# A change to a kernel

A Trainium2 kernel in Tile for eight cores. Each change is traced through the code before it is run; then its result is given, and at the end why.

## The inputs

From the reference program:

~~~python
D_MODEL = 1024
BATCH = 1
SEQ = 512
DEPTH = 1
MEM_LEN = 256
SSM_WIDTH = 512
SSM_GROUP = 16
SSM_GROUPS = SSM_WIDTH // SSM_GROUP
SSM_STATE = 64
SSM_DT_MIN = 1e-3
SSM_DT_MAX = 1e-1
SSM_EIG_CLIP = -1e-4
N_HEADS = 16
N_KV_HEADS = 4
HEAD_DIM = 64
GQA_GROUP = N_HEADS // N_KV_HEADS
CMP_BLOCK = 32
CMP_STRIDE = 16
CMP_HIDDEN = 256
SLC_BLOCK = 64
SLC_TOP_N = 8
WINDOW = 512
Q_BLOCK = 64
SEL_BIG = 1e9
X_HEADS = 4
X_HEAD_DIM = D_MODEL // X_HEADS
D_FF = 256 * ((8 * D_MODEL + 3 * 256 - 1) // (3 * 256))
DEEPNORM_ALPHA = (2.0 * DEPTH) ** 0.25
DEEPNORM_BETA = (8.0 * DEPTH) ** -0.25
LN_EPS = 1e-5
Q_WIDTH = N_HEADS * HEAD_DIM
KV_WIDTH = 2 * N_KV_HEADS * HEAD_DIM
IN_SPLITS = (SSM_WIDTH, Q_WIDTH, KV_WIDTH, KV_WIDTH, KV_WIDTH, 3 * N_HEADS, 2 * D_MODEL)
IN_WIDTH = sum(IN_SPLITS)
kernel_name = "hybrid_s5_nsa_deepnorm_layer"
~~~

The reference program's inputs, by name, type and shape, before any split over the cores:

~~~text
x: bfloat16 [1, 512, 1024]
mem: bfloat16 [1, 256, 1024]
ln_emb_g: bfloat16 [1024]
ln_emb_b: bfloat16 [1024]
w_in: bfloat16 [1, 1024, 5168]
ssm_a_re: bfloat16 [1, 32, 64]
ssm_a_im: bfloat16 [1, 32, 64]
ssm_b_re: bfloat16 [1, 32, 64, 16]
ssm_b_im: bfloat16 [1, 32, 64, 16]
ssm_c_re: bfloat16 [1, 32, 16, 64]
ssm_c_im: bfloat16 [1, 32, 16, 64]
ssm_d: bfloat16 [1, 512]
ssm_log_dt: bfloat16 [1, 32]
ssm_w_glu: bfloat16 [1, 512, 512]
ssm_b_glu: bfloat16 [1, 512]
ssm_w_out: bfloat16 [1, 512, 1024]
cmp_pos: bfloat16 [1, 2, 32, 64]
cmp_w1: bfloat16 [1, 2, 2048, 256]
cmp_b1: bfloat16 [1, 2, 256]
cmp_w2: bfloat16 [1, 2, 256, 64]
nsa_w_out: bfloat16 [1, 1024, 1024]
w_out: bfloat16 [1, 1024, 1024]
ln1_g: bfloat16 [1, 1024]
ln1_b: bfloat16 [1, 1024]
xattn_w_q: bfloat16 [1, 1024, 1024]
xattn_w_kv: bfloat16 [1, 1024, 2048]
xattn_w_o: bfloat16 [1, 1024, 1024]
ln2_g: bfloat16 [1, 1024]
ln2_b: bfloat16 [1, 1024]
ffn_w_in: bfloat16 [1, 1024, 5632]
ffn_w_out: bfloat16 [1, 2816, 1024]
ln3_g: bfloat16 [1, 1024]
ln3_b: bfloat16 [1, 1024]
~~~

## The kernel

This version passes the check below. Parts that the changes do not touch are left out, as marked.

~~~python
import contextlib
import math
import numpy as np
import ml_dtypes
from concourse import mybir, bass
BF = mybir.dt.bfloat16
F32 = mybir.dt.float32
ACT = mybir.ActivationFunctionType
ALU = mybir.AluOpType
AX = mybir.AxisListType.X
G8 = [list(range(8))]
AXES = ("core_a", "core_b", "hbm")
ALPHA = 2.0 ** 0.25
EPS = 1e-5
NEG = -1e30
MAGIC = 12582912.0
GC = 0.7978845608028654
def input_shard_spec():
    return {
        "x": (None, AXES, None),
        "ssm_a_re": (None, AXES, None),
        "ssm_a_im": (None, AXES, None),
# ... lines 23 to 30 left out
def _hilo(v):
    hi = np.float32(v).astype(ml_dtypes.bfloat16).astype(np.float32)
    lo = (np.float32(v) - hi).astype(ml_dtypes.bfloat16).astype(np.float32)
    return hi, lo
def _pack(cols, dt):
    off, arr, o = {}, [], 0
    for k, v in cols.items():
        off[k] = (o, v.shape[1])
        arr.append(v)
        o += v.shape[1]
    return np.concatenate(arr, 1).astype(dt), off
def _tables():
# ... lines 43 to 47 left out
    for nm, s in (("a8", 8 * ALPHA), ("a1", ALPHA)):
# ... lines 49 to 55 left out
    end = n[None, None, :] * 16 + 31
# ... lines 57 to 59 left out
    f["eps1"] = np.tile(np.array([[0.0, EPS]], np.float32), (128, 1))
    f["eps64"] = np.tile(np.array([[0.0, 64 * EPS]], np.float32), (128, 1))
# ... lines 62 to 79 left out
def kernel(tc, ins, outs):
# ... lines 81 to 87 left out
    kr_d = nc.inline_tensor(kr_np, "tab_kr")
    kc_d = nc.inline_tensor(kc_np, "tab_kc")
    V, S, P, T, SY = nc.vector, nc.scalar, nc.gpsimd, nc.tensor, nc.sync
    SYNC = mybir.DependencyInfo(mybir.DependencyClass.Sync, mybir.DependencyReason.DATA)
    with (
        tc.tile_pool(name="sb", bufs=1) as sb,
        tc.tile_pool(name="wk", bufs=2) as wk,
        tc.tile_pool(name="ps", bufs=4, space=bass.MemoryType.PSUM) as ps,
    ):
        def bank(name, tag="bank", bufs=4):
            return ps.tile([128, 512], F32, tag=tag, name=name, bufs=bufs)
        def bankb(name, tag="bank", bufs=4):
            return ps.tile([128, 1024], BF, tag=tag, name=name, bufs=bufs)
        phase = contextlib.ExitStack()
        early = phase.enter_context(tc.tile_pool(name="early", bufs=1))
        ew = phase.enter_context(tc.tile_pool(name="ew", bufs=2))
        def sbt(shape, dt, name):
            return sb.tile(shape, dt, name=name)
        def et(shape, dt, name, **kw):
            return early.tile(shape, dt, name=name, **kw)
        def bcast(o, i, pattern, kind):
            with tc.collective(replica_groups=G8, shared_outs=[o], sems=1) as cc:
                (r,) = cc.sems
                inc = cc.remote_dma_broadcast_einops(o, i, remote_sem=r, **{kind: pattern})
                cc.wait_inc(r, inc, acquire=[o])
        def ld(o, i, after=None, eng=None):
            d = (eng or SY).dma_start(out=o, in_=i)
            if after is not None:
                tc.add_manual_dep(d.ins, after.ins.name, SYNC, reason="load order")
            return d
        pid = SY.partition_id()
        kvh = pid // 2
        par = pid % 2
        xs = sbt([128, 512], BF, "xs")
        ld(xs[0:64, :], ins["x"][0, :, 0:512])
# ... lines 123 to 127 left out
        c2 = sbt([128, c2_np.shape[1]], BF, "c2")
        def cbm(k):
            if k in c1o:
                return c1[:, c1o[k][0]:c1o[k][0] + 128]
            return c2[:, c2o[k][0]:c2o[k][0] + 128]
        def cfm(k):
            o, n = fo[k]
            return cf[:, o:o + n]
        ident = cbm("ident")
# ... lines 137 to 139 left out
        w_in = ins["w_in"][0].rearrange("(k p) c -> p k c", p=128)
# ... lines 141 to 143 left out
        for j, nm in enumerate(("ssm_a_re", "ssm_a_im")):
# ... lines 145 to 151 left out
        ka = et([68, 2, 512], BF, "ka")
# ... lines 153 to 161 left out
        for j, base in enumerate((2048, 2560)):
            ld(wv[:, :, j * 64:j * 64 + 64], w_in[:, :, bass.ds(base + 256 + kvh * 64, 64)])
        ld(wv[:, :, 128:134], w_in[:, :, bass.ds(3072 + pid * 6, 6)])
        qa = et([68, 2, 512], BF, "qa")
        ld(qa[64:68], q_d[bass.ds(pid, 1)].rearrange("o r h t -> (o r) h t"))
        for j in range(2):
            ld(sC[:, j], ins[("ssm_c_re", "ssm_c_im")[j]][0].rearrange("g c n -> (g c) n"))
        def ln_norm(src, eps, o):
            n = o.name
            st = wk.tile([128, 6], F32, tag="ln_st", name="st_" + n)
            V.bn_stats(out=st[:], in_=src)
            mv = wk.tile([128, 2], F32, tag="ln_mv", name="mv_" + n)
            V.bn_aggr(out=mv[:], in_=st[:])
            V.scalar_tensor_tensor(out=mv[:, 1:2], in0=mv[:, 0:1], scalar=mv[:, 0:1], in1=mv[:, 1:2], op0=ALU.mult, op1=ALU.add)
            pp = bank("lnp_" + n)
            T.matmul(pp[:, 0:2], lhsT=cfm("pair"), rhs=mv[:], start=True, stop=True)
            ms = wk.tile([128, 2], F32, tag="ln_ms", name="ms_" + n)
            V.tensor_tensor(out=ms[:], in0=pp[:, 0:2], in1=cfm(eps), op=ALU.add)
            var = wk.tile([128, 1], F32, tag="ln_var", name="var_" + n)
            V.scalar_tensor_tensor(out=var[:], in0=ms[:, 0:1], scalar=ms[:, 0:1], in1=ms[:, 1:2], op0=ALU.mult, op1=ALU.subtract, reverse1=True)
            rs = wk.tile([128, 1], F32, tag="ln_rs", name="rs_" + n)
            P.tensor_tensor(out=rs[:], in0=var[:], in1=cfm("nhalf"), op=ALU.pow)
            for c in range(2):
                V.tensor_scalar(out=o[:, c * 256:c * 256 + 256], in0=src[:, c * 256:c * 256 + 256], scalar1=ms[:, 0:1], scalar2=rs[:],
                                op0=ALU.subtract, op1=ALU.mult)
        def ln_to_T(src, eps, gv, bv, o, nm):
            hn = wk.tile([128, 512], BF, tag="ln_hn", name="hn_" + nm)
            ln_norm(src, eps, hn[:])
            last = []
            for c in range(2):
                pt = bankb(f"lnt{c}_" + nm)
                for j2 in range(2):
                    j = c * 2 + j2
                    T.transpose(pt[:, j2 * 128:j2 * 128 + 128], hn[:, j * 128:j * 128 + 128], ident)
                for j2 in range(2):
                    j = c * 2 + j2
                    V.tensor_scalar(out=o[:, j, :], in0=pt[:, j2 * 128:j2 * 128 + 64], scalar1=gv[:, j:j + 1], scalar2=bv[:, j:j + 1],
                                    op0=ALU.mult, op1=ALU.add)
                    a = S.activation(o[:, 4 + j, :], pt[:, j2 * 128 + 64:j2 * 128 + 128], ACT.Identity, scale=gv[:, 4 + j:5 + j], bias=bv[:, 4 + j:5 + j])
            return a
        pve = bankb("vecE")
        T.transpose(pve[:, 0:16], vre[:], ident[0:16, 0:16])
        veE = sbt([128, 16], F32, "veE")
        V.tensor_copy(out=veE[:], in_=pve[:, 0:16])
        hT0 = sbt([128, 8, 64], BF, "hT0")
        go = ln_to_T(xs[:], "eps1", veE[:, 0:8], veE[:, 8:16], hT0[:], "e")
        hA = et([128, 8, 512], BF, "hA")
        bcast(hA[:], hT0[:], "R p k t -> S p k (R t)", "repeat")
# ... lines 210 to 213 left out
        vrow = sbt([40, 128], BF, "vrow")
        vo = {}
        r0 = 0
        for nm in ("ln1_g", "ln1_b", "ln2_g", "ln2_b"):
# ... lines 218 to 228 left out
        pos_nat = et([64, 64], BF, "pos_nat")
# ... lines 230 to 240 left out
        for j in range(2):
            ld(wxk[:, j], w_xkv[:, :, bass.ds(j * 1024 + kvh * 256, 256)], go)
        wxq = et([128, 8, 256], BF, "wxq")
        ld(wxq[:], ins["xattn_w_q"][0].rearrange("(k p) c -> p k c", p=128)[:, :, bass.ds(kvh * 256, 256)], go)
        wxo = et([128, 2, 1024], BF, "wxo")
        for j in range(2):
            ld(wxo[:, j, :], ins["xattn_w_o"][0, bass.ds(kvh * 256 + j * 128, 128), :], go)
        wm = et([128, 8, 2, 128], BF, "wm")
        for j in range(2):
            ld(wm[:, :, j, :], w_in[:, :, bass.ds(3120 + j * 1024 + pid * 128, 128)], go)
        def loadw(nm, kt, n, parts, after):
            t = sbt([128, kt, n], BF, "w_" + nm)
            src = ins[nm][0].rearrange("(k p) c -> p k c", p=128)
            st = kt // parts
            for i in range(parts):
                ld(t[:, i * st:(i + 1) * st, :], src[:, i * st:(i + 1) * st, :], after)
            return t
        wglu = loadw("ssm_w_glu", 4, 512, 1, go)
        wso = loadw("ssm_w_out", 4, 1024, 2, go)
        wno = loadw("nsa_w_out", 8, 1024, 4, go)
        wo = loadw("w_out", 8, 1024, 4, go)
        pt_ = bank("tpos", tag="py", bufs=1)
        T.matmul(pt_[:], lhsT=cbm("ones")[64:66, :], rhs=ka[64:66, 0, :], start=True, stop=True)
        dt_ = et([128, 2], F32, "dt_")
        d_ = S.activation(dt_[:], ldt[:], ACT.Exp)
        tc.add_manual_dep(d_.ins, go.ins.name, SYNC, reason="after the first norm")
        lre = et([128, 2], F32, "lre")
        V.tensor_scalar(out=lre[:], in0=sA[:, 0, :], scalar1=-1e-4, scalar2=None, op0=ALU.min)
        aim = et([128, 2], F32, "aim")
        V.tensor_copy(out=aim[:], in_=sA[:, 1, :])
        xr = et([128, 2], F32, "xr")
        V.tensor_tensor(out=xr[:], in0=lre[:], in1=dt_[:], op=ALU.mult)
# ... lines 273 to 275 left out
        V.tensor_tensor(out=th[:], in0=aim[:], in1=dt_[:], op=ALU.mult)
        kk = et([128, 2], F32, "kk")
        V.tensor_scalar(out=kk[:], in0=th[:], scalar1=1.0 / (2 * math.pi), scalar2=MAGIC, op0=ALU.mult, op1=ALU.add)
        V.tensor_scalar(out=kk[:], in0=kk[:], scalar1=-MAGIC, scalar2=None, op0=ALU.add)
        nu = et([128, 2], F32, "nu")
        V.scalar_tensor_tensor(out=nu[:], in0=kk[:], scalar=-6.28125, in1=th[:], op0=ALU.mult, op1=ALU.add)
        V.scalar_tensor_tensor(out=nu[:], in0=kk[:], scalar=-(2 * math.pi - 6.28125), in1=nu[:], op0=ALU.mult, op1=ALU.add)
        V.tensor_scalar(out=nu[:], in0=nu[:], scalar1=1.0 / (2 * math.pi), scalar2=None, op0=ALU.mult)
        sc = et([128, 2, 2, 512], BF, "sc")
        SCL = 6.283185
        for tr in range(2):
            for st in range(2):
                y1 = ew.tile([128, 512], F32, tag="ssm_tmp", name=f"twy{tr}{st}", bufs=4)
                S.activation(y1[:], pt_[:], ACT.Identity, scale=nu[:, st:st + 1], bias=cfm("quarter") if tr else 0.0)
                k1 = ew.tile([128, 512], F32, tag="ssm_tmp", name=f"twk{tr}{st}", bufs=4)
                V.tensor_scalar(out=k1[:], in0=y1[:], scalar1=MAGIC, scalar2=-MAGIC, op0=ALU.add, op1=ALU.add)
                V.tensor_tensor(out=y1[:], in0=y1[:], in1=k1[:], op=ALU.subtract)
                S.activation(sc[:, tr, st, :], y1[:], ACT.Sin, scale=SCL)
        s1 = et([128, 2], F32, "s1")
        S.activation(s1[:], nu[:], ACT.Sin, scale=SCL)
        sh = et([128, 2], F32, "sh")
        S.activation(sh[:], nu[:], ACT.Sin, scale=SCL / 2)
        f_ = et([128, 2, 2], F32, "f_")
        nr = et([128, 2], F32, "nr")
# ... lines 300 to 303 left out
        V.tensor_tensor(out=t0[:], in0=sh[:], in1=sh[:], op=ALU.mult)
        V.scalar_tensor_tensor(out=t0[:], in0=t0[:], scalar=-2.0, in1=mag[:], op0=ALU.mult, op1=ALU.mult)
        V.scalar_tensor_tensor(out=nr[:], in0=mag[:], scalar=-1.0, in1=t0[:], op0=ALU.add, op1=ALU.add)
        V.tensor_tensor(out=li[:], in0=mag[:], in1=s1[:], op=ALU.mult)
        V.tensor_tensor(out=t0[:], in0=lre[:], in1=lre[:], op=ALU.mult)
        V.tensor_tensor(out=t1[:], in0=aim[:], in1=aim[:], op=ALU.mult)
        V.tensor_tensor(out=dn[:], in0=t0[:], in1=t1[:], op=ALU.add)
        V.reciprocal(out=dn[:], in_=dn[:])
        V.tensor_tensor(out=t0[:], in0=nr[:], in1=lre[:], op=ALU.mult)
        V.tensor_tensor(out=t1[:], in0=li[:], in1=aim[:], op=ALU.mult)
        V.tensor_tensor(out=t0[:], in0=t0[:], in1=t1[:], op=ALU.add)
        V.tensor_tensor(out=f_[:, 0], in0=t0[:], in1=dn[:], op=ALU.mult)
        V.tensor_tensor(out=t0[:], in0=li[:], in1=lre[:], op=ALU.mult)
        V.tensor_tensor(out=t1[:], in0=nr[:], in1=aim[:], op=ALU.mult)
        V.tensor_tensor(out=t0[:], in0=t0[:], in1=t1[:], op=ALU.subtract)
        V.tensor_tensor(out=f_[:, 1], in0=t0[:], in1=dn[:], op=ALU.mult)
        def proj(w, m, name, **kw):
            p = bank(name, **kw)
            for k in range(8):
                T.matmul(p[0:m, :], lhsT=w(k), rhs=hA[:, k, :], start=k == 0, stop=k == 7)
            return p
        pq = proj(lambda k: wq[:, k, :], 128, "pq")
        S.activation(qa[0:64, 0, :], pq[0:64, :], ACT.Copy, scale=0.125)
        V.tensor_scalar(out=qa[0:64, 1, :], in0=pq[64:128, :], scalar1=0.125, scalar2=None, op0=ALU.mult)
        pk = proj(lambda k: wkk[:, k, :], 128, "pk")
        S.copy(ka[0:64, 0, :], pk[0:64, :])
        V.tensor_copy(out=ka[0:64, 1, :], in_=pk[64:128, :])
        pu = proj(lambda k: wu[:, k, :], 64, "pu")
        uT = et([64, 512], BF, "uT")
        S.copy(uT[:], pu[0:64, :])
        bbT = et([64, 2, 2, 128], BF, "bbT")
        fr = f_[:, 0].unsqueeze(2).to_broadcast([128, 2, 16])
# ... lines 336 to 349 left out
        V.tensor_copy(out=bbT[:].rearrange("p a b c -> p (a b c)"), in_=pB[0:64, 0:512])
# ... lines 351 to 353 left out
        for ri in range(2):
            ck = et([64, 4, 64], BF, f"cblk_{ri}")
            cdep = V.tensor_tensor(out=ck[:], in0=sC[:, ri, :].unsqueeze(1).to_broadcast([64, 4, 64]),
                            in1=indC.unsqueeze(2).to_broadcast([64, 4, 64]), op=ALU.mult)
            tc.add_manual_dep(cdep.ins, go.ins.name, SYNC, reason="after the first norm")
            for st in range(2):
                T.transpose(pC[:, (ri * 2 + st) * 64:(ri * 2 + st) * 64 + 64],
                            ck[:, 2 * st:2 * st + 2, :].rearrange("p g n -> p (g n)"), ident[0:64, 0:64])
        V.tensor_copy(out=cT[:, 0].rearrange("p s c -> p (s c)"), in_=pC[:, 0:128])
        V.tensor_scalar(out=cT[:, 1:3].rearrange("p a s c -> p (a s c)"), in0=pC[:, 0:256], scalar1=-1.0, scalar2=None, op0=ALU.mult)
        va = et([128, 4, 2, 65], BF, "va")
        P.memset(va[:, :, :, 64:65], 0.5)
# ... lines 366 to 370 left out
        g2T = et([64, 512], BF, "g2T")
        g2r = sbt([64, 8, 64], BF, "g2r")
# ... lines 373 to 388 left out
        def ssm_gen():
            for ri in range(2):
                for st in range(2):
                    pb = bank(f"pbu{ri}{st}")
                    T.matmul(pb[:], lhsT=bbT[:, ri, st, :], rhs=uT[:], start=True, stop=True)
                    S.copy(bu[:, ri, st, :], pb[:])
            yield
            tmps = []
            for o in range(2):
                a1 = ew.tile([128, 2, 512], BF, tag="ssm_tmp", name=f"ssmt{o}a", bufs=4)
                a2 = ew.tile([128, 2, 512], BF, tag="ssm_tmp", name=f"ssmt{o}b", bufs=4)
                V.tensor_tensor(out=a1[:], in0=bu[:, o], in1=sc[:, 1], op=ALU.mult)
                (V, P)[o].tensor_tensor(out=a2[:], in0=bu[:, 1 - o], in1=sc[:, 0], op=ALU.mult)
                tmps.append((a1, a2))
            yield
            prs = []
            plan = [(0, 1, 0), (0, 0, 2), (1, 0, 1), (1, 1, 2)]
            for o in range(2):
                a1, a2 = tmps[o]
                V.tensor_tensor(out=gg[:, o], in0=a1[:], in1=a2[:], op=ALU.add if o == 0 else ALU.subtract)
                for st in range(2):
                    V.tensor_tensor_scan(out=gs[:, o, st, :], data0=mag[:, st:st + 1].to_broadcast([128, 512]), data1=gg[:, o, st, :],
                                         initial=0.0, op0=ALU.mult, op1=ALU.add)
                    if st == 0:
                        yield
                for i in range(2 * o, 2 * o + 2):
                    ri, tr, cv = plan[i]
                    pr = ew.tile([128, 2, 512], BF, tag="ssm_tmp", name=f"ssmp{i}", bufs=4)
                    (P, P, V, V)[i].tensor_tensor(out=pr[:], in0=gs[:, ri], in1=sc[:, tr], op=ALU.mult)
                    prs.append(pr)
                yield
            yield
            py = bank("py", tag="py", bufs=1)
            for i, (ri, tr, cv) in enumerate(plan):
                for st in range(2):
                    T.matmul(py[0:64, :], lhsT=cT[:, cv, st, :], rhs=prs[i][:, st, :], start=(i == 0 and st == 0), stop=(i == 3 and st == 1))
            yield
            yx = et([64, 512], F32, "yx")
            sDf = et([64, 1], F32, "sDf")
            V.tensor_copy(out=sDf[:], in_=sD[:])
            V.scalar_tensor_tensor(out=yx[:], in0=uT[:], scalar=sDf[:], in1=py[0:64, :], op0=ALU.mult, op1=ALU.add)
            gq = et([64, 512], F32, "gq")
            S.activation(gq[:], yx[:], ACT.Square)
            S.activation(gq[:], gq[:], ACT.Identity, scale=0.044715, bias=1.0)
            V.tensor_tensor(out=gq[:], in0=gq[:], in1=yx[:], op=ALU.mult)
            S.activation(gq[:], gq[:], ACT.Tanh, scale=GC)
            V.scalar_tensor_tensor(out=g2T[:], in0=gq[:], scalar=1.0, in1=yx[:], op0=ALU.add, op1=ALU.mult)
            bcast(g2r[:], g2T[:], "R p (S t) -> S p R t", "rearrange")
            yield
        vecs = sbt([128, 40], F32, "vecs")
        hb = sbt([128, 4], F32, "hbglu")
        def cmp_gen():
            pvv = bankb("vecT", tag="py", bufs=1)
            T.transpose(pvv[:, 0:40], vrow[:], ident[0:40, 0:40])
            T.transpose(pvv[0:64, 64:128], pos_nat[:], ident[0:64, 0:64])
            V.tensor_copy(out=vecs[:], in_=pvv[:, 0:40])
            V.tensor_scalar(out=hb[:], in0=vecs[:, 32:36], scalar1=0.5, scalar2=None, op0=ALU.mult)
            V.tensor_copy(out=posT[0:64, :], in_=pvv[0:64, 64:96])
            V.tensor_copy(out=posT[64:128, :], in_=pvv[0:64, 96:128])
            pc = proj(lambda k: wc[:, k, :], 128, "pc")
            xc = et([128, 32, 32], BF, "xc")
            pcv = pc[:].rearrange("p (n s) -> p s n", s=16)
# ... lines 451 to 513 left out
            V.tensor_tensor(out=cfc[:], in0=rlc[:], in1=tzv[:, :, :, 0], op=ALU.mult)
            poc = bank("poc")
            for qt in range(4):
                T.matmul(poc[:, qt * 128:qt * 128 + 128], lhsT=pct[:, qt * 128:qt * 128 + 128], rhs=vcb[:], start=True, stop=True)
            yield
            V.tensor_tensor(out=ocs[:], in0=poc[:].rearrange("p (q h d) -> p q h d", q=4, h=2),
                            in1=cfc[:].unsqueeze(3).to_broadcast([128, 4, 2, 64]), op=ALU.mult)
            yield
        kvA = sbt([128, 8, 2, 1024], BF, "kvA")
        fold_out = []
        def fold_gen():
            memT = et([128, 8, 128], BF, "memT")
            pmt = bankb("pmt")
            for k in range(8):
                T.transpose(pmt[:, k * 128:k * 128 + 128], mem[:, k * 128:k * 128 + 128], ident)
            S.copy(memT[:].rearrange("p k m -> p (k m)"), pmt[:])
            yield
            pkv = bank("pkv")
            for j in range(2):
                for d in range(2):
                    for k in range(8):
                        T.matmul(pkv[:, (j * 2 + d) * 128:(j * 2 + d) * 128 + 128], lhsT=wxk[:, j, k, d * 128:d * 128 + 128], rhs=memT[:, k, :],
                                 start=k == 0, stop=k == 7)
            kvT = et([128, 2, 2, 128], BF, "kvT")
            S.activation(kvT[:, 0].rearrange("p a b -> p (a b)"), pkv[:, 0:256], ACT.Copy, scale=1.0 / 16)
            S.copy(kvT[:, 1].rearrange("p a b -> p (a b)"), pkv[:, 256:512])
            yield
            wqT = et([128, 2, 8, 128], BF, "wqT", tag="sh1")
            for d in range(2):
                pw = bankb(f"pwq{d}")
                for k in range(8):
                    T.transpose(pw[:, k * 128:k * 128 + 128], wxq[:, k, d * 128:d * 128 + 128], ident)
                S.copy(wqT[:, d].rearrange("p k m -> p (k m)"), pw[:])
                yield
            ab = et([128, 2, 1024], BF, "ab", tag="sh2")
            for c in range(2):
                pa = bank(f"pfa{c}")
                for k in range(4):
                    for d in range(2):
                        T.matmul(pa[:, k * 128:k * 128 + 128], lhsT=wqT[:, d, c * 4 + k, :], rhs=kvT[:, 0, d, :], start=d == 0, stop=d == 1)
                S.copy(ab[:, 0, c * 512:c * 512 + 512], pa[:])
                yield
            for c in range(2):
                pb = bank(f"pfb{c}")
                for d in range(2):
                    T.matmul(pb[:], lhsT=kvT[:, 1, d, :], rhs=wxo[:, d, c * 512:c * 512 + 512], start=d == 0, stop=d == 1)
                S.copy(ab[:, 1, c * 512:c * 512 + 512], pb[:])
            fold_out.append(ab)
            yield
        tmr = sbt([128, 8, 2, 64], BF, "tmr")
        def mixg_gen():
            tm = et([128, 2, 512], BF, "tm")
            for j in range(2):
                pm = proj(lambda k: wm[:, k, j, :], 128, f"pm{j}")
                S.activation(tm[:, j, :], pm[:], ACT.Tanh, scale=0.5)
                yield
            bcast(tmr[:], tm[:], "R p j (S t) -> S p R j t", "rearrange")
            yield
        m1 = sbt([128, 8, 64], BF, "m1")
        def glu_gen():
            gT2 = et([128, 4, 64], BF, "gT2")
            g2v = g2r[:].rearrange("p (k e) t -> p k e t", e=2)
            V.tensor_copy(out=gT2[0:64], in_=g2v[:, :, 0, :])
            S.copy(gT2[64:128], g2v[:, :, 1, :])
            pg = bank("pglu", tag="py", bufs=1)
            for ct in range(4):
                for kt in range(4):
                    T.matmul(pg[:, ct * 64:ct * 64 + 64], lhsT=wglu[:, kt, ct * 128:ct * 128 + 128], rhs=gT2[:, kt, :], start=kt == 0, stop=kt == 3)
            tg = et([128, 4, 64], BF, "tg")
            for ct in range(4):
                S.activation(tg[:, ct, :], pg[:, ct * 64:ct * 64 + 64], ACT.Tanh, bias=hb[:, ct:ct + 1], scale=0.25)
            y4 = et([128, 4, 64], BF, "y4")
            V.scalar_tensor_tensor(out=y4[:], in0=tg[:], scalar=1.0, in1=gT2[:], op0=ALU.add, op1=ALU.mult)
            yield
            pys = bank("pys", tag="py", bufs=1)
            for ct in range(8):
                for kt in range(4):
                    T.matmul(pys[:, ct * 64:ct * 64 + 64], lhsT=wso[:, kt, ct * 128:ct * 128 + 128], rhs=y4[:, kt, :], start=kt == 0, stop=kt == 3)
            yield
            V.scalar_tensor_tensor(out=m1[:], in0=tmr[:, :, 0, :], scalar=1.0, in1=pys[:].rearrange("p (k t) -> p k t", k=8), op0=ALU.add, op1=ALU.mult)
            yield
        oT = et([128, 512], BF, "oT")
        pos_t = {}
        pend = []
        def att_a(grp):
# ... lines 599 to 608 left out
            nm = ew.tile([128, 4], F32, tag="nm", name="nm" + nm_, bufs=3)
            V.tensor_reduce(out=nm[:, 0:nu], in_=p1[:, 0:nu * n].rearrange("p (u n) -> p u n", u=nu), axis=AX, op=ALU.max, negate=True)
            dg = ew.tile([128, 4, 128], BF, tag="dg", name="dg" + nm_, bufs=3)
# ... lines 612 to 614 left out
        def att_b(grp, dg):
# ... lines 616 to 629 left out
            pt = ew.tile([128, 512], BF, tag="pt", name="pt" + nm_, bufs=3)
            S.activation(pt[:, 0:nu * n], p2[:, 0:nu * n], ACT.Exp)
            return pt
        def att_c(grp, pt):
            qt, units = grp
            n = (qt + 1) * 128
            qs = slice(qt * 128, qt * 128 + 128)
            if units[0] == 0:
                pos_t[qt] = bank(f"po{qt}", tag="po", bufs=2)
            po = pos_t[qt]
            for i, un in enumerate(units):
                for kt in range(qt + 1):
                    T.matmul(po[:, un * 65:un * 65 + 65], lhsT=pt[:, i * n + kt * 128:i * n + kt * 128 + 128], rhs=va[:, kt, un // 2, :],
                             start=kt == 0, stop=kt == qt)
            if units[-1] != 3:
                return
            pov = po[:, 0:260].rearrange("p (k h d) -> p k h d", k=2, h=2)
            rl = ew.tile([128, 2, 2], F32, tag="rl", name=f"rl{qt}")
            V.reciprocal(out=rl[:], in_=pov[:, :, :, 64])
            V.tensor_tensor(out=rl[:], in0=rl[:], in1=tzv[:, qt, :, 1:3].rearrange("p h z -> p z h"), op=ALU.mult)
            os_ = ew.tile([128, 2, 2, 64], BF, tag="os", name=f"os{qt}", bufs=3)
            V.tensor_tensor(out=os_[:], in0=pov[:, :, :, 0:64], in1=rl[:].unsqueeze(3).to_broadcast([128, 2, 2, 64]), op=ALU.mult)
            pend.append((qt, os_))
        def att_d():
            qt, os_ = pend.pop(0)
            qs = slice(qt * 128, qt * 128 + 128)
            for kd in range(2):
                T.matmul(pot[:, qs], lhsT=os_[:, kd].rearrange("p h d -> p (h d)"), rhs=ident, start=po_first[0], stop=False, skip_group_check=True)
                po_first[0] = False
        groups = [(0, [0, 1, 2, 3]), (1, [0, 1]), (1, [2, 3])] + [(qt, [u]) for qt in (2, 3) for u in range(4)]
        ssm, cmpb, fold, mixg, glu = ssm_gen(), cmp_gen(), fold_gen(), mixg_gen(), glu_gen()
        def step(g):
            return next(g, "end") != "end"
        step(ssm)
        dgs, pts = {}, {}
        N = len(groups)
        for i in range(N + 2):
            if i < N:
                dgs[i] = att_a(groups[i])
            if i == 0:
                v_proj()
            step(ssm)
            if 0 <= i - 1 < N:
                pts[i - 1] = att_b(groups[i - 1], dgs[i - 1])
            if pend:
                att_d()
            if i >= 2:
                step(cmpb)
            if i >= 5:
                step(fold)
            if i >= 10:
                step(mixg)
            if i >= 11:
                step(glu)
            if 0 <= i - 2 < N:
                att_c(groups[i - 2], pts[i - 2])
        for g in (ssm, cmpb, mixg, fold, glu):
            while step(g):
                pass
        att_d()
        for qt in range(4):
            T.matmul(pot[:, qt * 128:qt * 128 + 128], lhsT=ocs[:, qt].rearrange("p h d -> p (h d)"), rhs=ident, start=False, stop=True, skip_group_check=True)
        oc = S.copy(oT[:], pot[:])
        oTr = sbt([128, 8, 64], BF, "oTr")
        bcast(oTr[:], oT[:], "R p (S t) -> S p R t", "rearrange")
        bcast(kvA[:], fold_out[0][:], "R p j c -> S p R j c", "repeat")
        phase.close()
        late = phase.enter_context(tc.tile_pool(name="late", bufs=1, reuse_waits="tile"))
        def lt(shape, dt, name):
            return late.tile(shape, dt, name=name)
        def resid(p, hT, key):
            first = [True, True]
            for s in ("h", "l"):
                for k in range(8):
                    hf = k // 4
                    T.matmul(p[hf * 64:hf * 64 + 64, (k % 4) * 128:(k % 4) * 128 + 128], lhsT=hT[:, k, :], rhs=cbm(key + s),
                             start=first[hf], stop=False, skip_group_check=True)
                    first[hf] = False
        def tokproj(p, aT, w):
            for k in range(8):
                for hf in range(2):
                    T.matmul(p[hf * 64:hf * 64 + 64, :], lhsT=aT(k), rhs=w(k, hf),
                             start=False, stop=k == 7, skip_group_check=True)
        def gvec(nm):
            return vecs[:, vo[nm]:vo[nm] + 8]
        pr1 = bank("pr1", tag="one", bufs=1)
        resid(pr1, hT0, "a8")
        mx = lt([128, 8, 64], BF, "mx")
        m2 = lt([128, 8, 64], BF, "m2")
        for c in range(2):
            pyn = bank(f"pyn{c}")
            for c4 in range(4):
                ct = c * 4 + c4
                for kt in range(8):
                    T.matmul(pyn[:, c4 * 64:c4 * 64 + 64], lhsT=wno[:, kt, ct * 128:ct * 128 + 128], rhs=oTr[:, kt, :], start=kt == 0, stop=kt == 7)
            hs = slice(c * 4, c * 4 + 4)
            V.scalar_tensor_tensor(out=m2[:, hs], in0=tmr[:, hs, 1, :], scalar=1.0, in1=pyn[:, 0:256].rearrange("p (k t) -> p k t", k=4), op0=ALU.add, op1=ALU.mult)
            V.tensor_tensor(out=mx[:, hs], in0=m1[:, hs], in1=m2[:, hs], op=ALU.add)
        tokproj(pr1, lambda k: mx[:, k, :], lambda k, hf: wo[:, k, hf * 512:hf * 512 + 512])
        h1T = lt([128, 8, 64], BF, "h1T")
        h1o = ln_to_T(pr1[:], "eps64", gvec("ln1_g"), gvec("ln1_b"), h1T[:], "1")
        wf = lt([128, 8, 2, 352], BF, "wf")
        w_f = ins["ffn_w_in"][0].rearrange("(k p) c -> p k c", p=128)
        for j in range(2):
            for i in range(2):
                ld(wf[:, i * 4:i * 4 + 4, j, :], w_f[:, i * 4:i * 4 + 4, bass.ds(j * 2816 + pid * 352, 352)], h1o)
        w2 = lt([128, 3, 1024], BF, "w2")
        ld(w2[:, 0:2, :], ins["ffn_w_out"][0, 0:256, :].rearrange("(k p) c -> p k c", p=128), h1o)
        ld(w2[0:96, 2, :], ins["ffn_w_out"][0, 256:352, :], h1o)
        g3 = lt([128, 2, 512], BF, "g3")
        for j, nm in enumerate(("ln3_g", "ln3_b")):
            for hf in range(2):
                ld(g3[hf * 64:hf * 64 + 64, j, :], ins[nm][0, hf * 512:hf * 512 + 512].partition_broadcast(64), h1o)
        pxs = bank("pxs")
        for k in range(8):
            for hf in range(2):
                T.matmul(pxs[hf * 64:hf * 64 + 64, :], lhsT=h1T[:, k, :], rhs=kvA[:, 4 * hf:4 * hf + 4, 0, k * 128:k * 128 + 128],
                         start=k == 0, stop=k == 7)
        pr2 = bank("pr2", tag="one", bufs=1)
        resid(pr2, h1T, "a1")
        xm = lt([128, 2], F32, "xm")
        V.tensor_reduce(out=xm[:], in_=pxs[:].rearrange("p (h m) -> p h m", h=2), axis=AX, op=ALU.max, negate=True)
        xp = lt([128, 2, 256], BF, "xp")
        xl = lt([128, 2], F32, "xl")
# ... lines 754 to 756 left out
        for hl in range(2):
            S.activation(xp[:, hl, :], pxs[:, hl * 256:hl * 256 + 256], ACT.Exp, bias=xm[:, hl:hl + 1], accum_out=xl[:, hl:hl + 1])
            V.reciprocal(out=xr2[:, hl:hl + 1], in_=xl[:, hl:hl + 1])
            V.tensor_scalar(out=xp[:, hl, :], in0=xp[:, hl, :], scalar1=xr2[:, hl:hl + 1], scalar2=None, op0=ALU.mult)
            for m in range(2):
                T.transpose(pxt[:, (hl * 2 + m) * 128:(hl * 2 + m) * 128 + 128], xp[:, hl, m * 128:m * 128 + 128], ident)
            V.tensor_copy(out=xpT[:, hl].rearrange("p b c d -> p (b c d)"), in_=pxt[:, hl * 256:hl * 256 + 256])
        order = [hf * 4 + hl * 2 + m for hl in range(2) for m in range(2) for hf in range(2)]
        tokproj(pr2, lambda k: xpT[:, order[k] // 2 % 2, order[k] % 2, order[k] // 4, :],
                lambda k, oh: kvA[:, order[k], 1, oh * 512:oh * 512 + 512])
        h2T = lt([128, 8, 64], BF, "h2T")
        ln_to_T(pr2[:], "eps1", gvec("ln2_g"), gvec("ln2_b"), h2T[:], "2")
        h2A = lt([128, 8, 512], BF, "h2A")
        bcast(h2A[:], h2T[:], "R p k t -> S p k (R t)", "repeat")
        pr3 = bank("pr3", tag="one", bufs=1)
        resid(pr3, h2T, "a1")
        act = lt([128, 3, 512], BF, "act")
        for ft in range(3):
            sz = 128 if ft < 2 else 96
            pgu = []
            for j in range(2):
                p = bank(f"pf{ft}{j}")
                for k in range(8):
                    T.matmul(p[0:sz, :], lhsT=wf[:, k, j, ft * 128:ft * 128 + sz], rhs=h2A[:, k, :], start=k == 0, stop=k == 7)
# ... lines 781 to 785 left out
        with tc.collective(replica_groups=G8, shared_outs=[y[:] for y in yrs], sems=4) as cc:
            sems = cc.sems
            incs = []
            def land(piece):
                cc.wait_inc(sems[piece], incs[piece], acquire=[yrs[piece][:]])
                for c2_ in range(2):
                    ct = piece * 2 + c2_
                    hf = ct // 4
                    for r in range(8):
                        T.matmul(pr3[hf * 64:hf * 64 + 64, (ct % 4) * 128:(ct % 4) * 128 + 128], lhsT=yrs[piece][:, r, c2_, :], rhs=ident,
                                 start=False, stop=r == 7, skip_group_check=True)
            for piece in range(4):
                yT = lt([128, 2, 512], BF, f"yT{piece}")
                for c2_ in range(2):
# ... lines 800 to 806 left out
                    else:
                        V.tensor_copy(out=yT[:, c2_, :], in_=p[:])
                incs.append(cc.remote_dma_broadcast_einops(yrs[piece][:], yT[:], remote_sem=sems[piece], rearrange="R p c (S t) -> S p R c t"))
                if piece >= 1:
                    land(piece - 1)
            land(3)
        on = lt([128, 512], F32, "on")
        ln_norm(pr3[:], "eps1", on[:])
        ob = lt([128, 2, 256], BF, "ob")
        oAs = [lt([128, 8, 256], BF, f"oA{c}") for c in range(2)]
        with tc.collective(replica_groups=G8, shared_outs=[o[:] for o in oAs], sems=2) as cc:
            sems = cc.sems
            incs = []
            for c in range(2):
                cs = slice(c * 256, c * 256 + 256)
                V.tensor_tensor(out=on[:, cs], in0=on[:, cs], in1=g3[:, 0, cs], op=ALU.mult)
                V.tensor_tensor(out=ob[:, c, :], in0=on[:, cs], in1=g3[:, 1, cs], op=ALU.add)
                incs.append(cc.remote_dma_broadcast_einops(oAs[c][:], ob[:, c, :], remote_sem=sems[c], repeat="R p c -> S p R c"))
            for c in range(2):
                cc.wait_inc(sems[c], incs[c], acquire=[oAs[c][:]])
        for c in range(2):
            for hf in range(2):
                ld(out[0, :, hf * 512 + c * 256:hf * 512 + c * 256 + 256].rearrange("(r t) c -> t r c", t=64), oAs[c][hf * 64:hf * 64 + 64, :, :],
                   eng=(SY, S)[hf])
        phase.close()
~~~

## The check

Each version is built for the chip and then run in the instruction-level simulator with its race detector on. The run must end, and the outputs must be finite and agree with the reference within bounds. A version can fail by a data race, a semaphore race, a deadlock, NaN or inf, wrong values, a read of memory that it has not written, or a refusal by the build. The simulator fills memory that was never written with NaN and refuses most reads of bytes that still belong to an earlier tile. Tile gives a tile its slot at its first write; tiles of one tag take their slots in the order in which the code first writes them, while other ready work may be reordered; a deadlock over slots is found when the kernel is built. The race detector takes semaphore waits and drains, with what follows from them, as order. Queue order serves between TensorE's matmuls and transposes, except in the row-tile case below; on another engine it does not order a compute instruction's write after an earlier compute instruction's read, whatever the distance. It also counts as data races, when nothing orders them, two engines on one PSUM bank and 32-partition quadrant, reads included; two matmuls from different row tiles of one tiling mode into one bank and quadrant; and two Pool instructions in which different Q7 cores both read or both write the same 16 partitions, the cores being counted from each operand's start partition. A wait on an engine's compute instruction covers its earlier compute instructions. Most reads of SBUF or PSUM bytes last written under another tensor's name are refused, padding included.

## Change 1, to the kernel above

~~~diff
--- before.py
+++ after.py
@@ -88,6 +88,7 @@
     kr_d = nc.inline_tensor(kr_np, "tab_kr")
     kc_d = nc.inline_tensor(kc_np, "tab_kc")
     V, S, P, T, SY = nc.vector, nc.scalar, nc.gpsimd, nc.tensor, nc.sync
+    NOSYNC = mybir.DependencyInfo(mybir.DependencyClass.NoSync, mybir.DependencyReason.DATA)
     SYNC = mybir.DependencyInfo(mybir.DependencyClass.Sync, mybir.DependencyReason.DATA)
     with (
         tc.tile_pool(name="sb", bufs=1) as sb,
@@ -99,6 +100,7 @@
         def bankb(name, tag="bank", bufs=4):
             return ps.tile([128, 1024], BF, tag=tag, name=name, bufs=bufs)
         phase = contextlib.ExitStack()
+        phase2 = contextlib.ExitStack()
         early = phase.enter_context(tc.tile_pool(name="early", bufs=1))
         ew = phase.enter_context(tc.tile_pool(name="ew", bufs=2))
         def sbt(shape, dt, name):
@@ -110,6 +112,8 @@
                 (r,) = cc.sems
                 inc = cc.remote_dma_broadcast_einops(o, i, remote_sem=r, **{kind: pattern})
                 cc.wait_inc(r, inc, acquire=[o])
+        def behind(later, earlier):
+            tc.add_manual_dep(later.ins, earlier.ins.name, NOSYNC, reason="issue order")
         def ld(o, i, after=None, eng=None):
             d = (eng or SY).dma_start(out=o, in_=i)
             if after is not None:
@@ -167,7 +171,11 @@
         for j in range(2):
             ld(sC[:, j], ins[("ssm_c_re", "ssm_c_im")[j]][0].rearrange("g c n -> (g c) n"))
         def ln_norm(src, eps, o):
-            n = o.name
+            ms, rs = ln_stats(src, eps, o.name)
+            for c in range(2):
+                V.tensor_scalar(out=o[:, c * 256:c * 256 + 256], in0=src[:, c * 256:c * 256 + 256], scalar1=ms[:, 0:1], scalar2=rs[:],
+                                op0=ALU.subtract, op1=ALU.mult)
+        def ln_stats(src, eps, n):
             st = wk.tile([128, 6], F32, tag="ln_st", name="st_" + n)
             V.bn_stats(out=st[:], in_=src)
             mv = wk.tile([128, 2], F32, tag="ln_mv", name="mv_" + n)
@@ -181,22 +189,28 @@
             V.scalar_tensor_tensor(out=var[:], in0=ms[:, 0:1], scalar=ms[:, 0:1], in1=ms[:, 1:2], op0=ALU.mult, op1=ALU.subtract, reverse1=True)
             rs = wk.tile([128, 1], F32, tag="ln_rs", name="rs_" + n)
             P.tensor_tensor(out=rs[:], in0=var[:], in1=cfm("nhalf"), op=ALU.pow)
-            for c in range(2):
-                V.tensor_scalar(out=o[:, c * 256:c * 256 + 256], in0=src[:, c * 256:c * 256 + 256], scalar1=ms[:, 0:1], scalar2=rs[:],
-                                op0=ALU.subtract, op1=ALU.mult)
+            return ms, rs
+        ln_last = [None]
+        def warm(n, after):
+            pd = bank("warm", tag="py", bufs=1)
+            for _ in range(n):
+                behind(T.matmul(pd[:], lhsT=ident, rhs=xs[:], start=True, stop=True), after)
         def ln_to_T(src, eps, gv, bv, o, nm):
             hn = wk.tile([128, 512], BF, tag="ln_hn", name="hn_" + nm)
             ln_norm(src, eps, hn[:])
-            last = []
             for c in range(2):
                 pt = bankb(f"lnt{c}_" + nm)
                 for j2 in range(2):
                     j = c * 2 + j2
-                    T.transpose(pt[:, j2 * 128:j2 * 128 + 128], hn[:, j * 128:j * 128 + 128], ident)
+                    ln_last[0] = T.transpose(pt[:, j2 * 128:j2 * 128 + 128], hn[:, j * 128:j * 128 + 128], ident)
                 for j2 in range(2):
                     j = c * 2 + j2
                     V.tensor_scalar(out=o[:, j, :], in0=pt[:, j2 * 128:j2 * 128 + 64], scalar1=gv[:, j:j + 1], scalar2=bv[:, j:j + 1],
                                     op0=ALU.mult, op1=ALU.add)
+                    if j == 1:
+                        V.tensor_scalar(out=o[:, 4 + j, :], in0=pt[:, j2 * 128 + 64:j2 * 128 + 128], scalar1=gv[:, 4 + j:5 + j], scalar2=bv[:, 4 + j:5 + j],
+                                        op0=ALU.mult, op1=ALU.add)
+                        continue
                     a = S.activation(o[:, 4 + j, :], pt[:, j2 * 128 + 64:j2 * 128 + 128], ACT.Identity, scale=gv[:, 4 + j:5 + j], bias=bv[:, 4 + j:5 + j])
             return a
         pve = bankb("vecE")
@@ -245,9 +259,8 @@
         wxo = et([128, 2, 1024], BF, "wxo")
         for j in range(2):
             ld(wxo[:, j, :], ins["xattn_w_o"][0, bass.ds(kvh * 256 + j * 128, 128), :], go)
-        wm = et([128, 8, 2, 128], BF, "wm")
-        for j in range(2):
-            ld(wm[:, :, j, :], w_in[:, :, bass.ds(3120 + j * 1024 + pid * 128, 128)], go)
+        wm = et([128, 8, 256], BF, "wm")
+        ld(wm[:], w_in[:, :, bass.ds(3120 + pid * 256, 256)], go)
         def loadw(nm, kt, n, parts, after):
             t = sbt([128, kt, n], BF, "w_" + nm)
             src = ins[nm][0].rearrange("(k p) c -> p k c", p=128)
@@ -259,8 +272,9 @@
         wso = loadw("ssm_w_out", 4, 1024, 2, go)
         wno = loadw("nsa_w_out", 8, 1024, 4, go)
         wo = loadw("w_out", 8, 1024, 4, go)
-        pt_ = bank("tpos", tag="py", bufs=1)
-        T.matmul(pt_[:], lhsT=cbm("ones")[64:66, :], rhs=ka[64:66, 0, :], start=True, stop=True)
+        pt_ = bank("tpos")
+        tpos = T.matmul(pt_[:], lhsT=cbm("ones")[64:66, :], rhs=ka[64:66, 0, :], start=True, stop=True)
+        behind(tpos, ln_last[0])
         dt_ = et([128, 2], F32, "dt_")
         d_ = S.activation(dt_[:], ldt[:], ACT.Exp)
         tc.add_manual_dep(d_.ins, go.ins.name, SYNC, reason="after the first norm")
@@ -280,7 +294,7 @@
         nu = et([128, 2], F32, "nu")
         V.scalar_tensor_tensor(out=nu[:], in0=kk[:], scalar=-6.28125, in1=th[:], op0=ALU.mult, op1=ALU.add)
         V.scalar_tensor_tensor(out=nu[:], in0=kk[:], scalar=-(2 * math.pi - 6.28125), in1=nu[:], op0=ALU.mult, op1=ALU.add)
-        V.tensor_scalar(out=nu[:], in0=nu[:], scalar1=1.0 / (2 * math.pi), scalar2=None, op0=ALU.mult)
+        nu_last = V.tensor_scalar(out=nu[:], in0=nu[:], scalar1=1.0 / (2 * math.pi), scalar2=None, op0=ALU.mult)
         sc = et([128, 2, 2, 512], BF, "sc")
         SCL = 6.283185
         for tr in range(2):
@@ -290,7 +304,7 @@
                 k1 = ew.tile([128, 512], F32, tag="ssm_tmp", name=f"twk{tr}{st}", bufs=4)
                 V.tensor_scalar(out=k1[:], in0=y1[:], scalar1=MAGIC, scalar2=-MAGIC, op0=ALU.add, op1=ALU.add)
                 V.tensor_tensor(out=y1[:], in0=y1[:], in1=k1[:], op=ALU.subtract)
-                S.activation(sc[:, tr, st, :], y1[:], ACT.Sin, scale=SCL)
+                sh_i = S.activation(sc[:, tr, st, :], y1[:], ACT.Sin, scale=SCL)
         s1 = et([128, 2], F32, "s1")
         S.activation(s1[:], nu[:], ACT.Sin, scale=SCL)
         sh = et([128, 2], F32, "sh")
@@ -317,10 +331,14 @@
         V.tensor_tensor(out=t1[:], in0=nr[:], in1=aim[:], op=ALU.mult)
         V.tensor_tensor(out=t0[:], in0=t0[:], in1=t1[:], op=ALU.subtract)
         V.tensor_tensor(out=f_[:, 1], in0=t0[:], in1=dn[:], op=ALU.mult)
+        junk = et([128, 2], F32, "junk")
+        behind(S.activation(junk[:], nu[:], ACT.Exp, scale=0.0), sh_i)
+        warm(12, ln_last[0])
+        proj_last = [None]
         def proj(w, m, name, **kw):
             p = bank(name, **kw)
             for k in range(8):
-                T.matmul(p[0:m, :], lhsT=w(k), rhs=hA[:, k, :], start=k == 0, stop=k == 7)
+                proj_last[0] = T.matmul(p[0:m, :], lhsT=w(k), rhs=hA[:, k, :], start=k == 0, stop=k == 7)
             return p
         pq = proj(lambda k: wq[:, k, :], 128, "pq")
         S.activation(qa[0:64, 0, :], pq[0:64, :], ACT.Copy, scale=0.125)
@@ -329,6 +347,7 @@
         S.copy(ka[0:64, 0, :], pk[0:64, :])
         V.tensor_copy(out=ka[0:64, 1, :], in_=pk[64:128, :])
         pu = proj(lambda k: wu[:, k, :], 64, "pu")
+        first_proj = proj_last[0]
         uT = et([64, 512], BF, "uT")
         S.copy(uT[:], pu[0:64, :])
         bbT = et([64, 2, 2, 128], BF, "bbT")
@@ -355,7 +374,7 @@
             ck = et([64, 4, 64], BF, f"cblk_{ri}")
             cdep = V.tensor_tensor(out=ck[:], in0=sC[:, ri, :].unsqueeze(1).to_broadcast([64, 4, 64]),
                             in1=indC.unsqueeze(2).to_broadcast([64, 4, 64]), op=ALU.mult)
-            tc.add_manual_dep(cdep.ins, go.ins.name, SYNC, reason="after the first norm")
+            behind(cdep, nu_last)
             for st in range(2):
                 T.transpose(pC[:, (ri * 2 + st) * 64:(ri * 2 + st) * 64 + 64],
                             ck[:, 2 * st:2 * st + 2, :].rearrange("p g n -> p (g n)"), ident[0:64, 0:64])
@@ -433,14 +452,16 @@
             V.tensor_tensor(out=gq[:], in0=gq[:], in1=yx[:], op=ALU.mult)
             S.activation(gq[:], gq[:], ACT.Tanh, scale=GC)
             V.scalar_tensor_tensor(out=g2T[:], in0=gq[:], scalar=1.0, in1=yx[:], op0=ALU.add, op1=ALU.mult)
-            bcast(g2r[:], g2T[:], "R p (S t) -> S p R t", "rearrange")
+            send("g", g2T[:])
+            yield
+            land("g")
             yield
         vecs = sbt([128, 40], F32, "vecs")
         hb = sbt([128, 4], F32, "hbglu")
         def cmp_gen():
             pvv = bankb("vecT", tag="py", bufs=1)
-            T.transpose(pvv[:, 0:40], vrow[:], ident[0:40, 0:40])
-            T.transpose(pvv[0:64, 64:128], pos_nat[:], ident[0:64, 0:64])
+            behind(T.transpose(pvv[:, 0:40], vrow[:], ident[0:40, 0:40]), first_proj)
+            behind(T.transpose(pvv[0:64, 64:128], pos_nat[:], ident[0:64, 0:64]), first_proj)
             V.tensor_copy(out=vecs[:], in_=pvv[:, 0:40])
             V.tensor_scalar(out=hb[:], in0=vecs[:, 32:36], scalar1=0.5, scalar2=None, op0=ALU.mult)
             V.tensor_copy(out=posT[0:64, :], in_=pvv[0:64, 64:96])
@@ -519,7 +540,7 @@
             V.tensor_tensor(out=ocs[:], in0=poc[:].rearrange("p (q h d) -> p q h d", q=4, h=2),
                             in1=cfc[:].unsqueeze(3).to_broadcast([128, 4, 2, 64]), op=ALU.mult)
             yield
-        kvA = sbt([128, 8, 2, 1024], BF, "kvA")
+        kvA = [sbt([128, 8, 1024], BF, f"kvA{j}") for j in range(2)]
         fold_out = []
         def fold_gen():
             memT = et([128, 8, 128], BF, "memT")
@@ -553,6 +574,7 @@
                         T.matmul(pa[:, k * 128:k * 128 + 128], lhsT=wqT[:, d, c * 4 + k, :], rhs=kvT[:, 0, d, :], start=d == 0, stop=d == 1)
                 S.copy(ab[:, 0, c * 512:c * 512 + 512], pa[:])
                 yield
+            send("A", ab[:, 0, :])
             for c in range(2):
                 pb = bank(f"pfb{c}")
                 for d in range(2):
@@ -564,10 +586,12 @@
         def mixg_gen():
             tm = et([128, 2, 512], BF, "tm")
             for j in range(2):
-                pm = proj(lambda k: wm[:, k, j, :], 128, f"pm{j}")
+                pm = proj(lambda k: wm[:, k, j * 128:j * 128 + 128], 128, f"pm{j}")
                 S.activation(tm[:, j, :], pm[:], ACT.Tanh, scale=0.5)
                 yield
-            bcast(tmr[:], tm[:], "R p j (S t) -> S p R j t", "rearrange")
+            send("tm", tm[:])
+            yield
+            land("tm")
             yield
         m1 = sbt([128, 8, 64], BF, "m1")
         def glu_gen():
@@ -590,7 +614,7 @@
                 for kt in range(4):
                     T.matmul(pys[:, ct * 64:ct * 64 + 64], lhsT=wso[:, kt, ct * 128:ct * 128 + 128], rhs=y4[:, kt, :], start=kt == 0, stop=kt == 3)
             yield
-            V.scalar_tensor_tensor(out=m1[:], in0=tmr[:, :, 0, :], scalar=1.0, in1=pys[:].rearrange("p (k t) -> p k t", k=8), op0=ALU.add, op1=ALU.mult)
+            V.scalar_tensor_tensor(out=m1[:], in0=tmr[:, 0:4].rearrange("p r j t -> p (r j) t"), scalar=1.0, in1=pys[:].rearrange("p (k t) -> p k t", k=8), op0=ALU.add, op1=ALU.mult)
             yield
         oT = et([128, 512], BF, "oT")
         pos_t = {}
@@ -657,6 +681,18 @@
                 T.matmul(pot[:, qs], lhsT=os_[:, kd].rearrange("p h d -> p (h d)"), rhs=ident, start=po_first[0], stop=False, skip_group_check=True)
                 po_first[0] = False
         groups = [(0, [0, 1, 2, 3]), (1, [0, 1]), (1, [2, 3])] + [(qt, [u]) for qt in (2, 3) for u in range(4)]
+        oTr = sbt([128, 8, 64], BF, "oTr")
+        dst = {"g": g2r, "tm": tmr, "oT": oTr, "A": kvA[0], "B": kvA[1]}
+        pat = {"g": ("rearrange", "R p (S t) -> S p R t"), "tm": ("rearrange", "R p j (S t) -> S p R j t"),
+               "oT": ("rearrange", "R p (S t) -> S p R t"), "A": ("repeat", "R p c -> S p R c"), "B": ("repeat", "R p c -> S p R c")}
+        ex = phase2.enter_context(tc.collective(replica_groups=G8, shared_outs=[v[:] for v in dst.values()], sems=5))
+        sem = dict(zip(dst, ex.sems))
+        incs = {}
+        def send(nm, src):
+            kind, p = pat[nm]
+            incs[nm] = ex.remote_dma_broadcast_einops(dst[nm][:], src, remote_sem=sem[nm], **{kind: p})
+        def land(nm):
+            ex.wait_inc(sem[nm], incs[nm], acquire=[dst[nm][:]])
         ssm, cmpb, fold, mixg, glu = ssm_gen(), cmp_gen(), fold_gen(), mixg_gen(), glu_gen()
         def step(g):
             return next(g, "end") != "end"
@@ -675,11 +711,11 @@
                 att_d()
             if i >= 2:
                 step(cmpb)
-            if i >= 5:
+            if i >= 3:
                 step(fold)
+            if i >= 7:
+                step(mixg)
             if i >= 10:
-                step(mixg)
-            if i >= 11:
                 step(glu)
             if 0 <= i - 2 < N:
                 att_c(groups[i - 2], pts[i - 2])
@@ -690,9 +726,10 @@
         for qt in range(4):
             T.matmul(pot[:, qt * 128:qt * 128 + 128], lhsT=ocs[:, qt].rearrange("p h d -> p (h d)"), rhs=ident, start=False, stop=True, skip_group_check=True)
         oc = S.copy(oT[:], pot[:])
-        oTr = sbt([128, 8, 64], BF, "oTr")
-        bcast(oTr[:], oT[:], "R p (S t) -> S p R t", "rearrange")
-        bcast(kvA[:], fold_out[0][:], "R p j c -> S p R j c", "repeat")
+        send("oT", oT[:])
+        land("oT")
+        land("A")
+        send("B", fold_out[0][:, 1, :])
         phase.close()
         late = phase.enter_context(tc.tile_pool(name="late", bufs=1, reuse_waits="tile"))
         def lt(shape, dt, name):
@@ -723,7 +760,7 @@
                 for kt in range(8):
                     T.matmul(pyn[:, c4 * 64:c4 * 64 + 64], lhsT=wno[:, kt, ct * 128:ct * 128 + 128], rhs=oTr[:, kt, :], start=kt == 0, stop=kt == 7)
             hs = slice(c * 4, c * 4 + 4)
-            V.scalar_tensor_tensor(out=m2[:, hs], in0=tmr[:, hs, 1, :], scalar=1.0, in1=pyn[:, 0:256].rearrange("p (k t) -> p k t", k=4), op0=ALU.add, op1=ALU.mult)
+            V.scalar_tensor_tensor(out=m2[:, hs], in0=tmr[:, 4 + 2 * c:6 + 2 * c].rearrange("p r j t -> p (r j) t"), scalar=1.0, in1=pyn[:, 0:256].rearrange("p (k t) -> p k t", k=4), op0=ALU.add, op1=ALU.mult)
             V.tensor_tensor(out=mx[:, hs], in0=m1[:, hs], in1=m2[:, hs], op=ALU.add)
         tokproj(pr1, lambda k: mx[:, k, :], lambda k, hf: wo[:, k, hf * 512:hf * 512 + 512])
         h1T = lt([128, 8, 64], BF, "h1T")
@@ -740,10 +777,12 @@
         for j, nm in enumerate(("ln3_g", "ln3_b")):
             for hf in range(2):
                 ld(g3[hf * 64:hf * 64 + 64, j, :], ins[nm][0, hf * 512:hf * 512 + 512].partition_broadcast(64), h1o)
+        land("B")
+        phase2.close()
         pxs = bank("pxs")
         for k in range(8):
             for hf in range(2):
-                T.matmul(pxs[hf * 64:hf * 64 + 64, :], lhsT=h1T[:, k, :], rhs=kvA[:, 4 * hf:4 * hf + 4, 0, k * 128:k * 128 + 128],
+                T.matmul(pxs[hf * 64:hf * 64 + 64, :], lhsT=h1T[:, k, :], rhs=kvA[0][:, 4 * hf:4 * hf + 4, k * 128:k * 128 + 128],
                          start=k == 0, stop=k == 7)
         pr2 = bank("pr2", tag="one", bufs=1)
         resid(pr2, h1T, "a1")
@@ -763,13 +802,14 @@
             V.tensor_copy(out=xpT[:, hl].rearrange("p b c d -> p (b c d)"), in_=pxt[:, hl * 256:hl * 256 + 256])
         order = [hf * 4 + hl * 2 + m for hl in range(2) for m in range(2) for hf in range(2)]
         tokproj(pr2, lambda k: xpT[:, order[k] // 2 % 2, order[k] % 2, order[k] // 4, :],
-                lambda k, oh: kvA[:, order[k], 1, oh * 512:oh * 512 + 512])
+                lambda k, oh: kvA[1][:, order[k], oh * 512:oh * 512 + 512])
         h2T = lt([128, 8, 64], BF, "h2T")
         ln_to_T(pr2[:], "eps1", gvec("ln2_g"), gvec("ln2_b"), h2T[:], "2")
         h2A = lt([128, 8, 512], BF, "h2A")
         bcast(h2A[:], h2T[:], "R p k t -> S p k (R t)", "repeat")
         pr3 = bank("pr3", tag="one", bufs=1)
         resid(pr3, h2T, "a1")
+        warm(10, ln_last[0])
         act = lt([128, 3, 512], BF, "act")
         for ft in range(3):
             sz = 128 if ft < 2 else 96
@@ -811,16 +851,16 @@
                     land(piece - 1)
             land(3)
         on = lt([128, 512], F32, "on")
-        ln_norm(pr3[:], "eps1", on[:])
         ob = lt([128, 2, 256], BF, "ob")
         oAs = [lt([128, 8, 256], BF, f"oA{c}") for c in range(2)]
+        ms, rs = ln_stats(pr3[:], "eps1", "on")
+        V.scalar_tensor_tensor(out=on[:], in0=pr3[:], scalar=ms[:, 0:1], in1=g3[:, 0, :], op0=ALU.subtract, op1=ALU.mult)
         with tc.collective(replica_groups=G8, shared_outs=[o[:] for o in oAs], sems=2) as cc:
             sems = cc.sems
             incs = []
             for c in range(2):
                 cs = slice(c * 256, c * 256 + 256)
-                V.tensor_tensor(out=on[:, cs], in0=on[:, cs], in1=g3[:, 0, cs], op=ALU.mult)
-                V.tensor_tensor(out=ob[:, c, :], in0=on[:, cs], in1=g3[:, 1, cs], op=ALU.add)
+                V.scalar_tensor_tensor(out=ob[:, c, :], in0=on[:, cs], scalar=rs[:], in1=g3[:, 1, cs], op0=ALU.mult, op1=ALU.add)
                 incs.append(cc.remote_dma_broadcast_einops(oAs[c][:], ob[:, c, :], remote_sem=sems[c], repeat="R p c -> S p R c"))
             for c in range(2):
                 cc.wait_inc(sems[c], incs[c], acquire=[oAs[c][:]])
~~~

### Trace

1. The hunks, in the diff's order.
- `NOSYNC`, `phase2` and `behind` are new. `ln_norm` is split and `ln_stats` returns `ms, rs`.
- `warm` writes a `py` bank, and `ln_to_T` moves the upper half of j=1 from S to V.
- `wm` becomes [128, 8, 256] with one load at `3120 + pid * 256`.
- `tpos` moves from tag `py` to `bank`. `junk`, `sh_i`, `nu_last` and `first_proj` are handles or scratch.
- `cdep` loses a SYNC edge and gains a NoSync one. The `vecT` transposes get NoSync edges.
- `kvA` becomes two tiles. One collective `ex` with five semaphores replaces four `bcast` calls.
- The m1 and m2 indices into `tmr` change.
- Starts move: fold from 5 to 3, mixg from 10 to 7, glu from 11 to 10.
- The final norm is re-associated.

2. Mixing gates. The load `w_in[:, :, bass.ds(3120 + pid * 256, 256)]` ends for pid 7 at 3120+1792+256 = 5168. IN_WIDTH is 512+1024+3*512+48+2048 = 5168, so it stays in bounds. Core R now holds 128-column chunks 2R and 2R+1 of the 2048. Gate 0 is chunks 0..7, that is R 0..3; gate 1 is R 4..7.
The send pattern "R p j (S t) -> S p R j t" fills `tmr` [128, 8, 2, 64]. m1 reads `tmr[:, 0:4]` as (r j), chunk 2r+j, giving [128, 8, 64], which is the k order of `pys`. For c=1, m2 reads `tmr[:, 6:8]`, gate 1 chunks 4..7, matching `hs` = 4:8. The strides r=128 and j=64 merge. Load, send and both readers agree.

3. Memory keys and values. `ab[:, 0, :]` goes to `kvA[0]` [128, 8, 1024] by "R p c -> S p R c". The `pxs` reader takes `kvA[0][:, 4hf:4hf+4, k*128:+128]`, 512 columns as before. The `pr2` reader takes `kvA[1][:, order[k], ...]`. Each name is the one its send wrote. The two tiles total 32 KiB per partition, as the single one did.

4. Do reads come after landings? By ssm's yields: the step before the loop does pbu, i=0 the products, i=1..4 the scans and products, i=5 the bare yield, i=6 `py`, i=7 `send("g")`, i=8 `land("g")`. fold: i=3 memT, 4 kvT, 5 and 6 wqT, 7 and 8 ab half 0, 9 `send("A")` and half 1. mixg: 7 and 8 tm, 9 `send("tm")`, 10 `land("tm")`. N is 1+2+8 = 11, so i runs to 12. glu reads g2r at 10, does pys at 11, and reads tmr at 12.
`oTr` is landed before `pyn`. A is landed before `phase.close()`, and B before `pxs`. Every remote read follows a `wait_inc` with `acquire` on the same tile.

5. Semaphores: can one send's increments meet another's wait? `sem = dict(zip(dst, ex.sems))` gives five names five distinct semaphores, each sent once and waited once. The later `incs = []` and `def land(piece)` rebind kernel-scope names, but `land("B")` precedes them and `send` is not called again. The generators were created earlier but first advance after `ex`, `send` and `land` exist. No NameError and no shared count.

6. `ab` while in flight. A reads half 0 while S writes half 1 by `S.copy(ab[:, 1, ...])`: disjoint bytes. B reads half 1, and `phase.close()` then releases `early` with no `land("B")` before it; the removed `bcast` had a wait there. Could late tiles overwrite `ab` under B? The pool opens with `reuse_waits="tile"`, and a tile's release depends on all of its accessors, the remote send being one. The old receive wait never proved that this core's own send had finished either, so `oT` already needed that release tracking. B's transfer needs only peers inside `ex`, which they entered earlier, so a late tile waiting on `ab` ends no cycle.

7. Tags `sh1` and `sh2` hold wqT and ab, and their partners are not printed. With bufs=1, moving fold two trips earlier could reverse an order. If a partner in cmp_gen came after `ab`, it would wait for B, which the code places after oT. The deciding lines in cmp_gen and the left-out declarations are unseen, so nothing rests on this beyond risk.

8. PSUM. Tags are bank 4, py 1, po 2, one 1: eight banks. Order on `py` in the printed lines: warm, vecT (i=2), py (6), pglu (10), pys (11), warm again. Each earlier tile's readers need nothing from the later one; `py` is read at i=7. `tpos` in `bank` is released by four activations that need only nu, which no matmul behind it feeds. pq, pk and pu therefore cannot block it.
The warm matmuls use the full array, `ident` and `xs`, `start=True, stop=True`, so no stale sums. The second set follows the reads of pys by slot release. The name "warm" is used twice; a slot goes by tag, and the printed lines state no uniqueness rule.

9. NoSync edges. Each joins instructions on one engine: T to T, V to V, S to S. Every target is earlier in code: `first_proj` precedes `vecT`, `nu_last` precedes `cdep`, `sh_i` precedes `junk`. No cycle. The SYNC edge lost on `cdep` was an ordering choice; its data come from `sC` and `indC` with tracked dependencies. `junk` is exp(0*nu) = 1, finite, and nobody reads it.

10. `ln_to_T`. For j=1, V now reads `pt[:, 192:256]` with scalars `gv[:, 5:6]` and `bv[:, 5:6]`, and writes `o[:, 5, :]`: the same function. V and S share that bank and its quadrants; the Trainium skill's PSUM page says that collides even for two reads. Tile serialises same-bank pairs of engines within a tensor. The return value `a` is still the j=3 activation.

11. Final norm: on = (pr3 - mean)*g, then ob = on*rs + b, algebraically the old result. `ms[:, 0:1]` and `rs` are F32 [128, 1] scalars. V takes one PSUM input, `pr3`; `g3` is in SBUF. `on` is written whole before either half is read. The second read of `pr3` on V follows the last landed matmul through the tracked dependency.

12. Scope order: `early` and `ew` close while `ex`, opened later, is still open. A collective is not a pool allocation, and existing collectives already contain tile creation. The Trainium skill does not say whether this nesting is refused.

13. Weighing. No certain fault was found. The riskiest new access is B's read of `ab` past `phase.close()`, closed by `reuse_waits="tile"` and release after all accessors. What remains is the unseen partners of `sh1` and `sh2` (a build-time deadlock) and the nesting of contexts. The forecast is a pass.

Verdict before the run: it passes the check (chance of passing: 72 in 100).

### Result

The version passed the check.

## Why change 1 passed

A near version failed with a data race:

~~~text
concourse.bass_interp.WorkerRaceCondition: Worker process crashed during simulation: 1 (exit code 1), 2 (exit code 1), 3 (exit code 1), 4 (exit code 1), 5 (exit code 1), 6 (exit code 1), 7 (exit code 1), 8 (exit code 1)
Worker 1 raised bass_rust.RaceCondition: Multi-core race on tmr_412: prior op issued by core 0, current op issued by core 0 (detected on core 0)
READ(tmr_412) without proper synchronization with prior op WRITE(tmr_412) that updates collective_2_88 to 2, but this READ only waited on collective_2_88 >= 0.
[cut]
~~~

From that version to this one:

~~~diff
--- before.py
+++ after.py
@@ -592,4 +592,6 @@
             send("tm", tm[:])
             yield
+            land("tm")
+            yield
         m1 = sbt([128, 8, 64], BF, "m1")
         def glu_gen():
@@ -726,5 +728,4 @@
         oc = S.copy(oT[:], pot[:])
         send("oT", oT[:])
-        land("tm")
         land("oT")
         land("A")
~~~

The place where it could most easily have broken is the read of `tmr` for `m1` in `glu_gen`. Here `wait_inc` executes nothing. It makes this core's later reads and writes of the acquired buffer wait for the count; a read that the code places earlier is not made to wait for it.

In the passing version `land("tm")` stands in `mixg_gen`. `mixg` starts at i=7, runs two projection trips, sends at 9 and lands at 10. `glu` starts at 10, does `pys` at 11 and reads `tmr` at 12, the last trip (N = 11, `range(N + 2)`).

The near version put `land("tm")` after `send("oT", oT[:])`, behind the loop and the drain. At i=12 the `m1` read had no declared count before it. The message fits: the READ of `tmr_412` "only waited on collective_2_88 >= 0", while a write by core 0 raised it to 2. A full landing there would be 16, from 2 per sender. The message does not name the reader; `m1` holds the only printed read of `tmr` that the code places before that line, since both `m2` reads follow it.

The rule comes from the settled behaviour of `wait_inc`; the message agrees. The kernel before the change was protected by `bcast`, which declared the wait directly after the send.

On a chip. No chip run of this version is shown, and a pass in the simulator leaves that open.

The trace in hindsight. The forecast was right. Step 4 decided it: it ran the yields by hand and put the `tm` landing at 10 and its first read at 12; the recount agrees, as do its counts for `ssm` and `fold`. One slip is in step 5: only the generator functions are defined before `ex`, while the generators themselves are created by `ssm, cmpb, fold, mixg, glu = ssm_gen(), ...`, after `send` and `land`. Its conclusion stands.

Step 7 rested on left-out partners of `sh1` and `sh2`, and step 12 on unknown builder behaviour; the pass settles both for this build: no slot deadlock, and the nesting of `ex` past `phase.close()` is accepted. Step 6's reading of the release of `ab` also held in the simulator.

To carry over. When a broadcast's send and its `wait_inc` are split across interleaved generators, step the generators by hand and check that the acquiring `wait_inc` is issued in the code before the first read of that buffer.
